# A change to a kernel

A Trainium2 kernel in raw Bass. Each change is traced through the code before it is run; then its result is given, and at the end why.

## The inputs

From the reference program:

~~~python
D_MODEL = 1024
BATCH = 1
SEQ = 512
DEPTH = 2
N_META = 16
BLOCK = 128
A_HEADS = 8
A_HEAD_DIM = 64
IDX_HEADS = 8
IDX_DIM = 64
TOPK_MAX = 256
N_BUCKETS = 32
MAX_DISTANCE = 128
B_HEADS = 4
B_QK_DIM = 128
B_V_DIM = 256
ROPE_BASE = 10000.0
C_HEADS = 16
C_HEAD_DIM = 64
D_FF = 2816
CONV_WIDTH = 3
EPS = 1e-6
A_Q = A_HEADS * A_HEAD_DIM
A_IQ = IDX_HEADS * IDX_DIM
B_QK = B_HEADS * B_QK_DIM
B_V = B_HEADS * B_V_DIM
EVEN_SPLITS = [A_Q, A_Q, A_Q, A_IQ, IDX_DIM, IDX_HEADS, B_QK, B_QK, B_V, B_V]
EVEN_IN = sum(EVEN_SPLITS)
EVEN_OUT = A_Q + B_V
C_W = C_HEADS * C_HEAD_DIM
ODD_IN = 3 * C_W
DEPTH_2 = 1
HEAD_DIM = 64
FOX_HEADS = 4
FOX_W = FOX_HEADS * HEAD_DIM
CONV_W = 256
CONV_K = 3
MLSTM_HEADS = 4
MLSTM_W = MLSTM_HEADS * HEAD_DIM
MLSTM_CHUNK = 64
SWA_Q_HEADS = 8
SWA_KV_HEADS = 2
SWA_W = SWA_Q_HEADS * HEAD_DIM
SWA_KV_W = SWA_KV_HEADS * HEAD_DIM
WINDOW = 128
Q_BLOCK = 128
REL_BUCKETS = 32
REL_MAX_DIST = 128
N_BRANCH = 4
IN_COLS = sum(SPLIT_SIZES)
def setup_inputs(seed=0):
    out = dict(first_inputs(seed))
    for name, value in second_inputs(seed + 1).items():
        if name != "x":
            out[name + "_2"] = value
    return out
def setup_inputs(seed=0):
    import zlib
    import numpy as np
    out = dict(_drawn_inputs(seed))
    spreads = {}
    factors = {'ffn_conv_b': 5.952,
     'fox_q_gain_2': 6.751,
     'fox_k_gain_2': 8.0,
     'mlstm_i_bias_2': 200.0,
     'mlstm_h_gain_2': 3.963,
     'swa_q_gain_2': 8.0,
     'swa_k_gain_2': 8.0,
     'swa_sinks_2': 171.665,
     'rel_bias_2': 2.968}
    for name, (base, spread) in spreads.items():
        noise = np.random.default_rng([zlib.crc32(name.encode()), seed]).standard_normal(out[name].shape)
        drawn = base * np.exp(spread * noise) if base else spread * noise
        out[name] = __import__('jax').numpy.asarray(drawn.astype(out[name].dtype))
    for name, factor in factors.items():
        out[name] = (out[name] * factor).astype(out[name].dtype)
    return out
~~~

## The kernel

This version passes the check below. Parts that the changes do not touch are left out, as marked.

~~~python
from contextlib import ExitStack, contextmanager
import numpy as np
import concourse.bass as bass
from concourse import mybir
F32 = mybir.dt.float32
F32R = mybir.dt.float32r
ALU = mybir.AluOpType
ACT = mybir.ActivationFunctionType
AX_X = mybir.AxisListType.X
P = 128
D = 1024
KB = D // P
META = 16
SEQ = 512
T1 = META + SEQ
# ... lines 16 to 21 left out
NEG = -1e30
CAP = 3.0e38
TAKEN = -3.4e38
TAKEN_LIMIT = -3.2e38
START = 3 * 16
LOADS_UNITS = 2
class Count:
# ... lines 29 to 35 left out
    def value(self):
        return self.n if self.i is None else self.i * self.per + self.n
# ... lines 38 to 42 left out
        self.sem, self.made, self.read = sem, Count(), {}
    def by(self, ins, k=1):
        ins.then_inc(self.sem, k)
        self.made.step(k)
# ... lines 47 to 50 left out
    def last(self, eng):
        eng.wait_ge(self.sem, self.made.value())
# ... lines 53 to 59 left out
    plan, at = {}, 0
    def add(name, units, trips=1):
# ... lines 62 to 90 left out
    at = 0
# ... lines 92 to 99 left out
CONSTS = {"ident": (0, 128), "ones": (128, 128), "causal": (256, 512), "causalT": (768, 128)}
NCONST = 896
EXTRA = {}
def lay_extra():
    at = 0
    for name, cols in (("flip", 128), ("cap", 128), ("blockones", 128), ("ntri", 128), ("nones", 128), ("rot", 128),
# ... lines 106 to 114 left out
TRI = 1360
def program(nc, xT, w_all, params, consts, extra, sinks, relb1, relb2, scratch, out):
    ctx = ExitStack()
    with ctx:
# ... lines 119 to 124 left out
        ps = ctx.enter_context(nc.psum_tensor("ps", [P, 8, 512], F32))
        X = sb("X", [P, KB, T1])
        Hh, Hl = sb("Hh", [P, KB, T1], F32R), sb("Hl", [P, KB, T1], F32R)
        YW = 10 * 512
        with nc.sbuf_tensor("Yf", [P, 2 * YW], F32) as Yf:
# ... lines 130 to 136 left out
        ARENA = 16700
        with nc.sbuf_tensor("arena_r", [P, ARENA], F32R) as arena_r:
# ... lines 139 to 146 left out
        ident, ones, causal, causalT = (const(n) for n in ("ident", "ones", "causal", "causalT"))
        class Cut:
            def __init__(self, at=0, arena=arena):
                self.at, self.arena = at, arena
                self.end = 2 * YW if arena is Yf else ARENA
            def __call__(self, words, rows=P, **dims):
                v = self.arena[0:rows, self.at:self.at + words]
                self.at += words
                assert self.at <= self.end, self.at
                if dims:
                    k = list(dims)
                    v = v.rearrange(f"p ({' '.join(k)} z) -> p {' '.join(k)} z", **dims)
                return v
# ... lines 160 to 170 left out
        y_ready = signal("y_ready")
        sq_made, sq_used, rms_sum, rms_std = (signal(n) for n in ("sq_made", "sq_used", "rms_sum", "rms_std"))
        n_hi = signal("n_hi")
        tables_landed = signal("tables_landed")
        out_stored = sem("out_stored")
        b_landed, v_written = sem("b_landed"), sem("v_written")
        sig = {n: signal(n) for n in (
            "g_conv", "g_silu", "prod_hi", "scores", "scores_read", "logits", "probs", "turned", "turn_copied",
            "pv", "pv_read", "recip", "yt", "yt_tmp", "yt_hi", "yt_lo", "cv_tmp", "cv_hi", "cv_lo", "idx",
# ... lines 180 to 186 stand in the diff
            "out_gate")}
        turn_done = [signal(f"turn_done{q}") for q in range(2)]
        turn_out = [signal(f"turn_out{q}") for q in range(2)]
        turn_count = {}
        block = ctx.enter_context(nc.Block())
        @contextmanager
        def loop(eng, trips, counts):
            with eng.Fori(0, trips) as i:
                for c, per in counts:
# ... lines 196 to 212 left out
        def pe_first(pe, units, T, before=None, both=False):
            js, ns = unit(*units[3])
            for group in [(k, units[:3]) for k in range(KB)] + [(k, units[3:]) for k in range(KB)]:
# ... lines 216 to 218 left out
                for stage, b in group[1]:
# ... lines 220 to 226 left out
                    for part, (w, x) in enumerate(((wh, Hh), (wh, Hl), (wl, Hh))):
                        for h, (c0, c1) in enumerate(halves(T)):
                            mm = pe.matmul(ps[:, 2 * j + h, 0:c1 - c0], w[:, j, k, :], x[:, k, c0:c1],
                                           start=(k == 0 and part == 0), stop=(k == KB - 1 and part == 2))
                    if k == KB - 1:
                        mm.then_inc(unit_done[j], 1)
                if k == NORM_AT and len(group[1]) == 3:
                    if before is not None:
# ... lines 235 to 238 left out
                    norm_pe(pe, T, js, both)
        def three_products(pe, bank, j, k, x, blk, first, last):
            for part, (w, x_) in enumerate(((wh, x[0]), (wh, x[1]), (wl, x[0]))):
                for h, (c0, c1) in enumerate(halves(T1)):
                    mm = pe.matmul(ps[:, bank + h, 0:c1 - c0], w[:, j, k, :], x_[:, blk, c0:c1],
                                   start=(first and part == 0), stop=(last and part == 2))
            return mm
        def woven_group(pe, u, k, bank, before, x=None, last=KB - 1):
            j, n = u % 4, u // 4 + 1
            if k == 0:
                pe.wait_ge(split_ready[j], n)
                if before is not None:
# ... lines 251 to 254 left out
        def woven_evac(v, u, bank, dst, scale=1.0):
            v.wait_ge(unit_done[u % 4], u // 4 + 1)
            o, src, r = cols(dst, T1), ps[:, bank:bank + 2, 0:264], cols(rs_view(T1), T1)
            if scale == 1.0:
                ins = v.tensor_tensor(o, src, r, ALU.mult)
            else:
                ins = v.scalar_tensor_tensor(out=o, in0=src, scalar=scale, in1=r, op0=ALU.mult, op1=ALU.mult)
# ... lines 262 to 266 left out
        def pe_units(pe, stage, T, src=None, blocks=tuple(range(KB)), groups=None, only=None, start=0, ready=None):
            sh, sl = src if src else (Hh, Hl)
            def body(i):
                for b in (range(stage.units) if only is None else only):
# ... lines 271 to 275 left out
                    for bank, (sh_, sl_), ks in gs:
                        for at, (k, blk) in enumerate(ks):
                            if ready is not None and b == 0:
                                pe.wait_ge(y_ready.sem, ready + k + 1)
                            for part, (w, x) in enumerate(((wh, sh_), (wh, sl_), (wl, sh_))):
                                for h, (c0, c1) in enumerate(halves(T)):
                                    mm = pe.matmul(ps[:, 2 * j + h + bank, 0:c1 - c0], w[:, j, k, :],
                                                   x[:, blk, c0:c1], start=(at == 0 and part == 0),
                                                   stop=(at == len(ks) - 1 and part == 2))
# ... lines 285 to 292 left out
        def evac_units(v, stage, T, dst, scale=1.0, only=None):
            r = cols(rs_view(T), T)
            for b in (range(stage.units) if only is None else only):
# ... lines 296 to 298 left out
                if scale == 1.0:
                    ins = v.tensor_tensor(o, acc(j, T), r, ALU.mult)
                else:
                    ins = v.scalar_tensor_tensor(out=o, in0=acc(j, T), scalar=scale, in1=r, op0=ALU.mult,
# ... lines 303 to 309 left out
        def split_hi(act, j, landed):
            act.wait_ge(raw_landed[j // 2], landed)
            act.activation(wh[:, j], raw[:, j // 2, :, P * (j % 2):P * (j % 2) + P], ACT.Copy).then_inc(hi_split, 1)
# ... lines 313 to 320 left out
        def evac_act(act, stage, T, dst, func, only=None):
            for b in (range(stage.units) if only is None else only):
# ... lines 323 to 336 left out
        YBLK = {T: (lambda part, T=T: part[:, 0:(KB if T == T1 else 10) * T].rearrange("p (b t) -> p b t", t=T))
                for T in (T1, T2)}
        def norm_views(T, both=False):
            cut = Cut()
            sq, total = cut(4 * T, a=4), cut(T)
            return (sq, total) + ((cut(4 * T, a=4), cut(T)) if both else ())
        def first_rs():
            return Yf[:, KB * T1:KB * T1 + T2]
        def rsqrt(act, done, dst, src, bias, scale):
            acts.by(act.activation(dst, src, ACT.Ln, bias=bias, scale=scale))
            acts.last(act)
            done.by(act.activation(dst, dst, ACT.Exp, scale=-0.5))
        def norm_pe(pe, T, j, both):
            views = norm_views(T, both)
# ... lines 351 to 353 left out
            if both:
                mm = pe.matmul(ps[:, 2 * j + 1, :], ones, views[3], start=True, stop=True)
            rms_sum.by(mm)
        def norm_act(act, stage, T, off, gain, first, then=None, both=False):
            views = norm_views(T, both)
            if stage is not None:
                act.preload_act_table_set("natural_log_exp_and_others")
            for b in range(KB):
                if stage is None and b == 2:
                    for j in (2, 3):
                        split_hi(act, j, 16)
                if stage is None:
# ... lines 366 to 370 left out
                n_hi.by(act.activation(Hh[:, b, 0:T], x, ACT.Copy, scale=param(gain, b)))
                if stage is not None:
# ... lines 373 to 376 left out
                if both:
                    ins = act.activation(views[2][:, b % 4], x, ACT.Square, scale=param("g_final", b))
# ... lines 379 to 383 left out
            if stage is None:
                rms_std.by(act.activation(cols(rs, T), acc(j, T), ACT.Sqrt, bias=eps[:, 0:1], scale=1.0 / D))
            elif both:
# ... lines 387 to 391 left out
            if then is not None:
                act.preload_act_table(then)
        def norm_dve(v, stage, T, off, gain, first, full=None, both=False):
            views = norm_views(T, both)
            for b in range(KB + 1):
                if b < KB and stage is not None:
                    residual_unit(v, stage, full or T, 0 if full else off, b // 4, b % 4)
                if b:
# ... lines 400 to 405 left out
                    for sq, total in ((views[0], views[1]), (views[2], views[3]))[:1 + both] if both else (views,):
# ... lines 407 to 410 left out
                        if both and total is views[1]:
# ... lines 412 to 416 left out
            if both:
# ... lines 418 to 424 left out
            if stage is None:
                dve.by(v.reciprocal(rs, rs))
                dve.last(v)
        def ffn_views(T):
            cut = Cut()
            return cut(2 * (T + 2), a=2), cut(2 * T, a=2), cut(2 * T, a=2), cut(2 * T, a=2)
        def ffn_act(act, l, T):
            gs, c1, sg, t = ffn_views(T)
            conv = l < 2
            for c, (m0, n) in enumerate(CHUNKS):
                st = PLAN[f"ffn{l}_up{c}"]
                counts = [(sig["prod_hi"].made, 2), (sig["g_silu"].made, 2)]
                if conv:
                    counts.append((sig["g_conv"].reader("act"), 2))
                with loop(act, n // 2, counts) as i:
# ... lines 440 to 447 left out
                    for mm in range(2):
                        j, k = unit(st, 2 + mm, i)
                        act.wait_ge(acc_free[j], k)
                        sig["prod_hi"].by(act.activation(
                            YBLK[T](Yh)[:, bass.ds(i * 2 + mm, 1), :].rearrange("p a n -> p (a n)"), t[:, mm], ACT.Copy))
# ... lines 453 to 457 left out
        def ffn_dve(v, l, T, off):
# ... lines 459 to 461 left out
            for c, (m0, n) in enumerate(CHUNKS):
# ... lines 463 to 465 left out
                if conv:
                    counts.append((sig["g_conv"].made, 2))
# ... lines 468 to 517 left out
        def turn_pe(pe, jobs, between=None, base=6, first=0):
            for n, (parts, _) in enumerate(jobs, first):
# ... lines 520 to 522 left out
                for src, col in parts:
                    p, f = src.shape
                    mm = flip_over(pe, ps[0:f, base + q, col:col + p], src)
# ... lines 526 to 528 left out
        def flip_over(pe, dst, src):
            p, f = src.shape
            if f == P and p == P:
                return pe.transpose(dst, src, ident)
            return pe.matmul(dst, src, ident[0:p, 0:p], start=True, stop=True)
# ... lines 534 to 538 left out
        def turn_copy(eng, who, jobs, scale=1.0, between=None, base=6, first=0):
            c = turn_count.setdefault(who, [0, 0])
            for n, (_, copies) in enumerate(jobs, first):
# ... lines 542 to 548 left out
                for a, (rows, bank_cols, dst) in enumerate(copies):
                    src = ps[0:rows, base + q, bank_cols[0]:bank_cols[1]]
                    if len(dst.shape) == 3:
                        src = src.rearrange("p (a b) -> p a b", a=dst.shape[1])
                    if who == "act":
                        ins = eng.activation(dst, src, ACT.Copy, scale=scale)
                    else:
                        ins = eng.tensor_scalar(dst, src, scale, None, ALU.mult)
                    if a == len(copies) - 1:
                        turn_out[q].by(ins)
        def v_jobs(vT, V, T, nb):
            jobs = []
            for s in range(-(-T // P)):
                R = min(P, T - P * s)
                for b0 in range(0, nb, 4):
                    n = min(4, nb - b0)
                    jobs.append(([(vT[:, b0 + b, P * s:P * s + R], P * b) for b in range(n)],
                                 [(R, (0, P * n), V[0:R, s, P * b0:P * (b0 + n)])]))
            return jobs
        def yturn_pe(pe, jobs, normed=None):
            for n, job in enumerate(jobs):
                if normed is not None:
# ... lines 571 to 574 left out
                for b, src in enumerate(srcs):
                    mm = flip_over(pe, ps[:, 4 + n % 2, b * src.shape[0]:(b + 1) * src.shape[0]], src)
                sig["yt"].by(mm)
            sig["yt_lo"].take(pe, "pe", min(2, len(jobs)))
        def yturn_views(n, job, T):
            nb, R = len(job["srcs"]), job["srcs"][0].shape[0]
            src = ps[:, 4 + n % 2, 0:nb * R].rearrange("p (a b) -> p a b", a=nb)
            hi, lo = (YBLK[T](y)[:, job["y0"]:job["y0"] + nb, job["c0"]:job["c0"] + R] for y in (Yh, Yl))
            return nb, R, src, hi, lo
        def yturn_act(act, jobs, T):
            for n, job in enumerate(jobs):
                nb, R, src, hi, lo = yturn_views(n, job, T)
                sig["yt"].take(act, "act")
                if "mult" in job:
                    sig["yt_tmp"].take(act, "act")
                    src = job["tmp"][:, n % 2, 0:nb * R].rearrange("p (a b) -> p a b", a=nb)
                sig["yt_hi"].by(act.activation(hi, src, ACT.Copy))
        def yturn_dve(v, jobs, T):
            for n, job in enumerate(jobs):
                nb, R, src, hi, lo = yturn_views(n, job, T)
                sig["yt"].take(v, "dve")
                if "mult" in job:
                    for b, (gain, other) in enumerate(job["mult"]):
                        ins = v.scalar_tensor_tensor(out=job["tmp"][:, n % 2, b * R:(b + 1) * R],
                                                     in0=src[:, b], scalar=gain, in1=other, op0=ALU.mult,
                                                     op1=ALU.mult)
                    sig["yt_tmp"].by(ins)
                    src = job["tmp"][:, n % 2, 0:nb * R].rearrange("p (a b) -> p a b", a=nb)
                    sig["yt_tmp"].last(v)
                sig["yt_hi"].take(v, "dve")
                sig["yt_lo"].by(v.tensor_tensor(lo, src, hi.bitcast(F32), ALU.subtract))
        def attn_columns(small):
            return [small[:, 4 * a:4 * a + 4] for a in range(6)]
        def attn_pe(pe, cases, L, PT):
            N = len(cases)
            for n in range(N + 3):
                if n < N:
                    c = cases[n]
# ... lines 613 to 617 left out
                    sig["scores"].by(mm)
                if 0 <= n - 2 < N:
                    m, c = n - 2, cases[n - 2]
                    sig["probs"].take(pe, "pe")
                    for a, (c0, nk, _) in enumerate(c["tiles"]):
                        mm = flip_over(pe, ps[0:nk, 4 + m % 2, a * c["R"]:(a + 1) * c["R"]],
                                       L[0:c["R"], m % 3, c0:c0 + nk])
                    sig["turned"].by(mm)
                if n >= 3:
                    m, c = n - 3, cases[n - 3]
# ... lines 628 to 630 left out
                    for a, (c0, nk, val) in enumerate(c["tiles"]):
                        mm = pe.matmul(ps[0:c["R"], 6 + m % 2, 0:64], PT[0:nk, m % 2, a * c["R"]:(a + 1) * c["R"]],
                                       val, start=(a == 0), stop=(a == len(c["tiles"]) - 1))
# ... lines 634 to 636 left out
        def attn_act(act, cases, L, PT, small):
            N = len(cases)
            mx, nm, sm, es, den, rc = attn_columns(small)
            for n in range(N + 3):
                if n < N:
                    c, a = cases[n], n % 4
                    R, K = c["R"], c["K"]
                    sig["logits"].take(act, "act")
                    if c.get("sink") is not None:
                        act.activation(es[0:R, a:a + 1], c["sink"], ACT.Exp, bias=nm[0:R, a:a + 1])
                    lg = L[0:R, n % 3, 0:K]
                    sig["probs"].by(act.activation(lg, lg, ACT.Exp, bias=nm[0:R, a:a + 1],
                                                   accum_out=sm[0:R, a:a + 1]))
                if 0 <= n - 2 < N:
                    m, c = n - 2, cases[n - 2]
                    R = c["R"]
                    sig["turned"].take(act, "act")
                    full = sum(1 for _, nk, _ in c["tiles"] if nk == P)
                    pieces = [(P, 0, full * R)] if full else []
                    if full < len(c["tiles"]):
                        pieces.append((c["tiles"][-1][1], full * R, (full + 1) * R))
                    for rows, c0, c1 in pieces:
                        ins = act.activation(PT[0:rows, m % 2, c0:c1], ps[0:rows, 4 + m % 2, c0:c1], ACT.Copy)
                    sig["turn_copied"].by(ins)
                if n >= 3:
                    m, c, a = n - 3, cases[n - 3], (n - 3) % 4
# ... lines 663 to 665 left out
                    sig["pv_read"].by(act.activation(c["out"], ps[0:R, 6 + m % 2, 0:64], ACT.Copy,
                                                     scale=rc[0:R, a:a + 1]))
        def attn_dve(v, cases, L, PT, small, between=None):
            N = len(cases)
            mx, nm, sm, es, den, rc = attn_columns(small)
            for n in range(N + 3):
                if n < N:
                    c, a = cases[n], n % 4
                    R, K = c["R"], c["K"]
                    sig["scores"].take(v, "dve")
                    if n >= 3:
                        sig["turned"].take(v, "dve")
                    lg = L[0:R, n % 3, 0:K]
                    if c["mask"] is None:
                        (bank, c0, c1, at, bias), = c["adds"]
                        sig["scores_read"].by(v.tensor_tensor_reduce(
                            out=lg, in0=ps[0:R, 2 * (n % 2) + bank, c0:c1], in1=bias, scale=1.0, scalar=-3.4e38,
                            op0=ALU.add, op1=ALU.max, accum_out=mx[0:R, a:a + 1]))
                        sig["scores_read"].last(v)
                    else:
                        for x, (bank, c0, c1, at, bias) in enumerate(c["adds"]):
                            src, dst = ps[0:R, 2 * (n % 2) + bank, c0:c1], L[0:R, n % 3, at:at + c1 - c0]
                            if bias.shape[1] == 1:
                                ins = v.tensor_scalar(dst, src, bias, None, ALU.add)
                            else:
                                ins = v.tensor_tensor(dst, src, bias, ALU.add)
                        sig["scores_read"].by(ins)
                        sig["scores_read"].last(v)
                        dve.by(v.tensor_tensor_reduce(out=lg, in0=lg, in1=c["mask"], scale=1.0, scalar=-3.4e38,
                                                      op0=ALU.add, op1=ALU.max, accum_out=mx[0:R, a:a + 1]))
                        dve.last(v)
                    if c.get("sink") is not None:
                        ins = v.tensor_scalar(nm[0:R, a:a + 1], mx[0:R, a:a + 1], c["sink"], -1.0, ALU.max, ALU.mult)
                    else:
                        ins = v.tensor_scalar(nm[0:R, a:a + 1], mx[0:R, a:a + 1], -1.0, None, ALU.mult)
# ... lines 701 to 703 left out
                if n >= 3:
                    m, c, a = n - 3, cases[n - 3], (n - 3) % 4
# ... lines 706 to 710 left out
                    if c.get("sink") is not None:
# ... lines 712 to 723 left out
        def tables_store(act, which, cut_views):
            vec = cut_views[2]
            sig["v_made"].take(act, "act")
            sig["v_copied"].by(act.activation(vec, ps[0:8, 7, 0:384], ACT.Copy))
# ... lines 728 to 735 left out
        def tables_copy(act, cut_views):
            sig["tb_made"].take(act, "act")
            sig["tb_copied"].by(act.activation(cut_views[5], ps[:, 0:4, :].rearrange("p a b -> p (a b)"), ACT.Copy))
        def tables_split(v, hi, lo):
            sig["tb_copied"].take(v, "dve")
            sig["tb_lo"].by(v.tensor_tensor(lo, ps[:, 0:4, :].rearrange("p a b -> p (a b)"), hi.bitcast(F32),
                                            ALU.subtract))
        def tables_dve(v, cut_views):
            sig["memset_done"].by(v.memset(cut_views[0][32:33], NEG))
# ... lines 745 to 749 left out
        def tables_flip(pe, which, cut_views):
# ... lines 751 to 754 left out
            sig["tb_made"].by(mm)
        S_BANK, F_BANK, T_BANK, O_AT, M_AT_BANK = 0, 4, 2, 6, 7
        def both(bank):
            return ps[:, bank:bank + 2, :].rearrange("p a b -> p (a b)")
        def pairs_views(cut, tail):
            L, PT = cut(4 * T1, a=2, h=2), cut(2 * 640, h=2)
            D, small = tail(4 * P, a=2, h=2), tail(16)
            mx, nm, sm, rc = (small[:, 4 * a:4 * a + 4].rearrange("p (a h) -> p a h", a=2) for a in range(4))
            return dict(L=L, PT=PT, D=D, mx=mx, nm=nm, sm=sm, rc=rc)
        def pairs_pe(pe, cases, p, done=0, fill=None):
            N = len(cases)
            for n in range(N + 2):
                if fill:
                    fill(n)
# ... lines 769 to 775 stand in the diff
                if 0 <= n - 2 < N:
                    m, c = n - 2, cases[n - 2]
                    R = c["R"]
                    pe.wait_ge(sig["p_copied"].sem, done + m + 1)
                    if m:
                        pe.wait_ge(sig["p_lo"].sem, done + m)
                    for a, (c0, nk, turned, copied, vals) in enumerate(c["tiles"]):
                        for hh in range(2):
                            mm = pe.matmul(ps[64 * hh:64 * hh + 64, O_AT, 0:R], vals[hh], copied[hh], start=(a == 0),
                                           stop=(a == len(c["tiles"]) - 1), skip_group_check=True)
                    sig["p_av"].by(mm)
                if 0 <= n - 1 < N:
                    m, c = n - 1, cases[n - 1]
                    R = c["R"]
                    pe.wait_ge(sig["p_diag"].sem, done + m + 1)
                    for hh in range(2):
                        for c0, nk, turned, copied, vals in c["tiles"]:
                            mm = pe.matmul(turned[hh], p["L"][0:R, m % 2, hh, c0:c0 + nk],
                                           p["D"][0:R, m % 2, hh, 0:R], start=True, stop=True)
                    sig["p_turned"].by(mm)
        def pairs_act(act, cases, p, done=0, fill=None):
            N = len(cases)
            for n in range(N + 2):
                if fill:
                    fill(n)
                if n < N:
# ... lines 802 to 810 stand in the diff
                    m, c = n - 2, cases[n - 2]
                    yb, q0 = c["y"]
                    act.wait_ge(sig["p_av"].sem, done + m + 1)
                    sig["p_hi"].by(act.activation(c["yh"], ps[:, O_AT, 0:c["R"]], ACT.Copy))
                if 0 <= n - 1 < N:
                    m, c = n - 1, cases[n - 1]
                    act.wait_ge(sig["p_turned"].sem, done + m + 1)
                    for dst, src in c["copies"]:
                        ins = act.activation(dst, src, ACT.Copy)
                    sig["p_copied"].by(ins)
        def pairs_dve(v, cases, p, done=0, fill=None, between=None):
            N = len(cases)
            for n in range(N + 2):
                if fill:
                    fill(n)
                if n < N:
                    c, a = cases[n], n % 2
                    R, K = c["R"], c["K"]
# ... lines 829 to 839 stand in the diff
                        between(n)
                    v.wait_ge(sig["p_exp"].sem, done + n + 1)
                    dve.by(v.reciprocal(p["rc"][0:R, a], p["sm"][0:R, a]))
                    dve.last(v)
                    for hh in range(2):
                        ins = v.tensor_scalar(p["D"][0:R, a, hh, 0:R], ident[0:R, 0:R], p["rc"][0:R, a, hh:hh + 1],
                                              None, ALU.mult)
                    sig["p_diag"].by(ins)
                if 0 <= n - 2 < N:
                    m, c = n - 2, cases[n - 2]
                    v.wait_ge(sig["p_hi"].sem, done + m + 1)
                    sig["p_lo"].by(v.tensor_tensor(c["yl"], ps[:, O_AT, 0:c["R"]], c["yh"].bitcast(F32),
                                                   ALU.subtract))
        def dsa_views():
            cut = Cut()
            iq, ikk = cut(4 * T1, b=4), cut(T1)
            w = Cut()
            rq, rk = w(2 * T1, b=2), w(2 * T1, b=2)
            at = cut.at
            rvT = cut(4 * T1, b=4)
            hank = Cut(at)(2048)
            at = cut.at
            V = cut(5 * 512, t=5)
            w = Cut(at)
            onehot, vec, flip = w(384, rows=33), w(384, rows=8), w(128)
            relu = Cut(at)(4 * 512, a=2, h=2)
            A = cut(1344)
            at = cut.at
            tail = Cut(YW + KB * T1, Yf)
            p = pairs_views(cut, tail)
            w = Cut(at)
            vT, iwT = w(4 * T1, b=4), w(T1, rows=8)
            cap = tail(P)
            split = Cut(cut.at, arena_r)
            TBh, TBl, ident_r = split(2048), split(2048), split(P)
# ... lines 875 to 887 stand in the diff
            return a[64 * (h % 2):64 * (h % 2) + 64, h // 2, c0:c1]
        QTILE = [(0, META)] + [(META + P * i, META + P * i + P) for i in range(4)]
        def dsa_cases(d):
            cases = []
# ... lines 892 to 898 stand in the diff
                            bank = S_BANK + hh if i < 4 or hh == 0 else F_BANK
# ... lines 900 to 907 stand in the diff
                                scores.append((sc[0:R, P * i:K], ql, head(d["k"], h, 0, META), i in (0, 4)))
                            for TB in (d["TBh"], d["TBl"]):
                                if part == 2 and i:
                                    w = min(2, i) * P
                                    scores.append((sc[0:R, P * i - w:P * i], one, TB[:, h, 2 * P - w:2 * P], False))
                                if part == 3 and i < 2:
                                    a = (P, P - META)[i]
                                    scores.append((sc[0:R, P * i:K], one, TB[0:R, h, a:a + META], False))
                    for s in range(i):
                        tiles.append((P * s, P, [ps[:, T_BANK + hh, P * s:P * s + R] for hh in range(2)],
                                      [d["p"]["PT"][:, hh, P * s:P * s + R] for hh in range(2)],
                                      [d["V"][:, s + 1, P * b + 64 * hh:P * b + 64 * hh + 64] for hh in range(2)]))
                    meta = [ps[0:META, M_AT_BANK, P * hh:P * hh + R] for hh in range(2)]
                    tiles.append((P * i, META, meta, [d["PTm"][:, hh, 0:R] for hh in range(2)],
                                  [d["V"][0:META, 0, P * b + 64 * hh:P * b + 64 * hh + 64] for hh in range(2)]))
                    turned = ps[0:META, M_AT_BANK, 0:2 * P].rearrange("p (h c) -> p h c", h=2)
# ... lines 924 to 931 stand in the diff
            iw = [(d["iwT"][:, QTILE[i][0]:QTILE[i][1]], 8 * (i - 1)) for i in range(1, 5)]
            return [(iw, [(P, (0, 32), d["iwt"])])]
        def dsa_v_jobs(d):
            return [([(d["vT"][:, b, q0:q1], P * b) for b in range(4)], [(q1 - q0, (0, 512), d["V"][0:q1 - q0, i])])
                    for i, (q0, q1) in enumerate(QTILE)]
        AFILL = PLAN["a_v"].first
        BFILL = PLAN["b_v0"].first
        TICKS = 12 * KB
        INDEX = {12 + 4 * m: m for m in range(16)}
        VTURN = {78 + 3 * n: n for n in range(5)}
        def a_bank(u):
            return F_BANK + 2 * (u % 2)
        def dsa_pe(pe):
# ... lines 945 to 947 left out
            for tick in range(TICKS):
# ... lines 949 to 952 left out
                if tick == 10:
                    sig["tb_lo"].take(pe, "pe")
                    turn_pe(pe, dsa_turns(d), base=0)
                if tick in INDEX:
# ... lines 957 to 962 left out
                    for hh in range(2):
                        mm = pe.matmul(ps[:, 2 * (m % 2) + hh, 0:P * i], head(d["iq"], 2 * b + hh, *QTILE[i]),
                                       d["ikk"][64 * hh:64 * hh + 64, META:META + P * i], start=True, stop=True)
                    sig["idx"].by(mm)
                if tick in VTURN:
                    if VTURN[tick] == 0:
                        pe.wait_ge(sig["idx_relu"].sem, 16)
                    turn_pe(pe, [dsa_v_jobs(d)[VTURN[tick]]], base=0, first=VTURN[tick])
                woven_group(pe, u, tick % KB, a_bank(u), u - 2 if u >= AFILL + 2 else u - 4)
            turned_all(pe, "pe")
            def fill(n):
                if n < 16:
# ... lines 975 to 980 stand in the diff
                    pe.wait_ge(acc_free[(BFILL + 7) % 4], (BFILL + 7) // 4 + 1)
            pairs_pe(pe, dsa_cases(d), d["p"], 0, fill)
        def dsa_act(act):
            d = dsa_views()
            split_after(act, PLAN["a_iq"], range(4))
            a = EXTRA["cap"][0]
            act.dma_start(d["cap"], extra[:, a:a + P]).then_inc(tables_landed.sem, 16)
            split_after(act, PLAN["a_small"], range(2))
            for tick in range(TICKS):
                if tick == 4:
                    tables_copy(act, d["tables"])
# ... lines 992 to 997 stand in the diff
                    m = INDEX[tick]
                    i = m // 4 + 1
                    act.wait_ge(sig["idx"].sem, m + 1)
                    if m >= 2:
                        act.wait_ge(sig["idx_added"].sem, 2 * (m - 1))
                    sig["idx_relu"].by(act.activation(d["relu"][:, m % 2, :, 0:P * i],
                                                      ps[:, 2 * (m % 2):2 * (m % 2) + 2, 0:P * i], ACT.Relu))
                if tick in VTURN:
                    act.wait_ge(sig["idx_added"].sem, 32)
# ... lines 1007 to 1010 left out
        def dsa_dve(v):
# ... lines 1012 to 1016 left out
            v.tensor_tensor(cols(d["iwT"], T1), ps[0:8, 2 * j:2 * j + 2, 0:264], cols(rs_view(T1)[0:8], T1),
                            ALU.mult).then_inc(acc_free[j], 1)
            ROUNDS = (KEEP - META) // 8
            def top_k(i, r0, r1):
                rest = d["masks"][i][:, 0:P * i]
                if r0 == 0:
                    diag = rest[:, P * (i - 1):P * i]
                    dve.by(v.tensor_tensor(diag, diag, d["cap"], ALU.min))
                    dve.last(v)
                for _ in range(r0, r1):
                    dve.by(v.max(d["m8"], rest))
                    dve.last(v)
# ... lines 1029 to 1040 stand in the diff
                    tables_split(v, *d["TBhl"])
                    v.wait_ge(tables_landed.sem, 16)
                if tick == 10:
                    turn_copy(v, "dve", dsa_turns(d), base=0)
                    turned_all(v, "dve")
                if tick in INDEX:
                    m = INDEX[tick]
                    i, b = m // 4 + 1, m % 4
                    A = d["masks"][i][:, 0:P * i]
                    v.wait_ge(sig["idx_relu"].sem, m + 1)
                    for hh in range(2):
                        r, w = d["relu"][:, m % 2, hh, 0:P * i], d["iwt"][:, i - 1, 2 * b + hh:2 * b + hh + 1]
# ... lines 1053 to 1071 left out
            made = [(d["rvT"], b) for b in range(4)] + [(d["rq"], 0), (d["rq"], 1), (d["rk"], 0), (d["rk"], 1)]
            def fill(n):
                if n % 2 and n < 16:
                    a, b = made[n // 2]
                    woven_evac(v, BFILL + n // 2, F_BANK, a[:, b, :])
            pairs_dve(v, dsa_cases(d), d["p"], 0, fill, lambda n: n < 7 and top_k(4, 2 * n, 2 * n + 2))
        def ret_views():
            cut = Cut()
            q, k = cut(2 * T1, b=2), cut(2 * T1, b=2)
            st, mv, sd = cut(6), cut(20, a=10), cut(10)
            cut = Cut(5 * T1)
            at = cut.at
            AT = cut(2 * TRI, b=2)
            vT = Cut(at)(4 * T1, b=4)
            V, G = cut(5 * 512, t=5), cut(4 * T1, b=4)
            at = cut.at
            O = cut(5 * 512, t=5)
            rt = Cut(at)(2 * T1, a=2)
            decay, cos, sin, rot = cut(2 * T1, b=2), cut(T1), cut(T1), cut(P)
            tmp = cut(1024, a=2)
            return dict(q=q, k=k, qk=(q, k), AT=AT, vT=vT, V=V, G=G, O=O, rt=rt, decay=decay, cos=cos, sin=sin,
# ... lines 1093 to 1096 left out
        def ret_ys(d, g):
            return [dict(srcs=[d["O"][0:min(P, T1 - P * t), t, P * b:P * b + P] for b in range(4)], y0=4 * g, c0=P * t,
# ... lines 1099 to 1104 left out
        def ret_pe(pe, g):
            d = ret_views()
            if g == 0:
                pe.wait_ge(sig["p_logits"].sem, 20)
# ... lines 1109 to 1135 left out
            turn_pe(pe, v_jobs(d["vT"], d["V"], T1, 4))
# ... lines 1137 to 1144 left out
            for n, (hh, t, R) in enumerate(RET_OUTS):
                if n >= 2:
                    sig["ret_copied"].take(pe, "pe")
                for s in range(t + 1):
                    a = TILE_AT[s] + P * (t - s)
                    mm = pe.matmul(ps[0:R, 4 + n % 2, 0:256], d["AT"][0:KEYTILE[s][1], hh, a:a + R],
                                   d["V"][0:KEYTILE[s][1], s, 256 * hh:256 * hh + 256], start=(s == 0), stop=(s == t))
# ... lines 1152 to 1154 left out
        def ret_act(act, g):
# ... lines 1156 to 1166 left out
            turn_copy(act, "act", v_jobs(d["vT"], d["V"], T1, 4))
            for n, (hh, t, R) in enumerate(RET_OUTS):
                sig["ret_o"].take(act, "act")
                sig["ret_copied"].by(act.activation(d["O"][0:R, t, 256 * hh:256 * hh + 256],
                                                    ps[0:R, 4 + n % 2, 0:256], ACT.Copy))
            sig["ret_var"].take(act, "act")
            sig["ret_std"].by(act.activation(d["sd"], d["mv"][:, :, 1], ACT.Sqrt, bias=eps[:, 0:1]))
            yturn_act(act, ret_ys(d, g), T1)
        def ret_dve(v, g):
# ... lines 1176 to 1192 left out
            if g:
                evac_units(v, PLAN["b_v1"], T1, d["vT"])
# ... lines 1195 to 1197 left out
            turn_copy(v, "dve", v_jobs(d["vT"], d["V"], T1, 4))
# ... lines 1199 to 1225 left out
        def stick_views():
            cut = Cut()
            V = cut(5 * 1024, t=5)
            at = cut.at
            L, E, A = cut(2 * TRI, h=2), cut(4 * 432, a=2, h=2), cut(4 * 432, a=2, h=2)
            vT = Cut(at)(8 * T1, b=8)
            ntri, nones, mask = cut(P), cut(P), cut(288)
            split = Cut(cut.at, arena_r)
            mask_r, ident_r = split(288), split(P)
            return dict(V=V, L=L, E=E, A=A, vT=vT, ntri=ntri, nones=nones, mask=mask, mask_r=mask_r, ident_r=ident_r)
# ... lines 1236 to 1264 left out
        def stick_z(pe, d, n):
# ... lines 1266 to 1273 left out
            if STEP_MASK[x]:
                m0, m1 = STEP_MASK[x]
                for hh in range(2):
                    pe.matmul(ps[:, bank + hh, 0:m1 - m0], d["ident_r"], d["mask_r"][:, m0:m1], start=True, stop=True)
            for s, c0, c1, at in STEP_PARTS[x]:
                R = KEYTILE[s][1]
                for hh in range(2):
                    r = slice(64 * hh, 64 * hh + 64)
                    mm = pe.matmul(ps[0:R, bank + hh, at:at + c1 - c0], k[r, P * s:P * s + R], q[r, c0:c1],
                                   start=STEP_MASK[x] is None, stop=True, skip_group_check=True)
            sig["z_made"].by(mm)
        def stick_cum(pe, d, m):
# ... lines 1286 to 1290 left out
            for hh in range(2):
                for s, c0, c1, at in STEP_PARTS[x]:
                    R = KEYTILE[s][1]
                    def add(tri, s2, lo):
                        rows, a = KEYTILE[s2][1], L_AT[s2] - P * s2
                        return pe.matmul(ps[0:R, bank + hh, at + lo - c0:at + c1 - c0], d[tri][0:rows, 0:R],
                                         d["L"][0:rows, hh, a + lo:a + c1], start=False, stop=True,
# ... lines 1298 to 1303 left out
        def stick_av(pe, d, m):
# ... lines 1305 to 1308 left out
            for s, c0, c1, at in STEP_PARTS[x]:
                R = KEYTILE[s][1]
                for h, (h0, h1) in enumerate(halves(T1)):
                    lo, hi = max(c0, h0), min(c1, h1)
                    if lo < hi:
                        for hh in range(2):
                            mm = pe.matmul(ps[64 * hh:64 * hh + 64, O_BANK + h, lo - h0:hi - h0],
                                           d["V"][0:R, s, P * b + 64 * hh:P * b + 64 * hh + 64],
                                           d["A"][0:R, m % 2, hh, at + lo - c0:at + hi - c0],
# ... lines 1318 to 1331 left out
        def stick_pe(pe):
# ... lines 1333 to 1340 left out
            turn_pe(pe, v_jobs(d["vT"], d["V"], T1, 8), lambda n: after[n] and stick_group(pe, *after[n]))
# ... lines 1342 to 1367 left out
        def stick_act(act):
# ... lines 1369 to 1375 left out
            turn_copy(act, "act", v_jobs(d["vT"], d["V"], T1, 8),
                      between=lambda n: n == 5 and split_after(act, CQK, (0,)))
            act.wait_ge(tables_landed.sem, 16 + 128 + 48)
            act.activation(d["ident_r"], ident, ACT.Copy)
            sig["mask_ready"].by(act.activation(d["mask_r"], d["mask"], ACT.Copy))
            split_after(act, CQK, (1,))
            for n in range(STEPS + 2):
                if n < STEPS:
# ... lines 1384 to 1391 left out
                    acts.by(act.activation(e, e, ACT.Exp, scale=-1.0))
                    acts.last(act)
                    sig["z_log"].by(act.activation(e, e, ACT.Ln, bias=1.0))
                if 0 <= n - 1 < STEPS:
# ... lines 1396 to 1400 left out
                    sig["a_exp"].by(act.activation(d["A"][:, m % 2, :, 0:w], ps[:, bank:bank + 2, 0:w], ACT.Exp))
# ... lines 1402 to 1410 left out
        def stick_dve(v):
            d = stick_views()
            L = d["L"]
# ... lines 1414 to 1492 left out
        def fox_views():
            cut = Cut()
            vT, V = cut(2 * T2, b=2), cut(4 * 256, t=4)
# ... lines 1496 to 1500 left out
            L = cut(3 * T2, a=3)
            at = cut.at
            PT = cut(2 * 512, a=2)
# ... lines 1504 to 1513 left out
        def fox_cases(d):
            return [dict(R=P, K=P * (t + 1), adds=[(0, 0, P * (t + 1), 0, d["NC"][:, h, 0:P * (t + 1)])],
                         mask=causal[:, 512 - P * (t + 1):512],
                         qk=[(head(d["q"], h, P * t, P * t + P), head(d["k"], h, 0, P * (t + 1)), 0, 0)],
                         tiles=[(P * s, P, d["V"][:, s, 64 * h:64 * h + 64]) for s in range(t + 1)],
# ... lines 1519 to 1641 left out
        def mlstm_views():
# ... lines 1643 to 1645 left out
            vT = Cut(at)(2 * T2, b=2)
            V = cut(4 * 4 * 65, t=4, h=4)
# ... lines 1648 to 1768 left out
        def swa_views():
            cut = Cut()
            q, k = cut(4 * T2, b=4), cut(2 * T2, b=2)
            V, TB = cut(4 * P, t=4), cut(2048)
# ... lines 1773 to 1776 left out
            L, PT, small = cut(3 * 256, a=3), cut(2 * 256, a=2), cut(28)
# ... lines 1778 to 1787 left out
        def swa_cases(d):
            cases = []
            for t in range(4):
                for h in range(8):
                    k0 = max(t - 1, 0) * P
                    K = P * (t + 1) - k0
                    po = 64 * (h % 2)
                    cases.append(dict(
# ... lines 1796 to 1798 left out
                        tiles=[(P * a, P, d["V"][:, k0 // P + a, 64 * (h // 4):64 * (h // 4) + 64])
# ... lines 1800 to 1910 left out
        def _(sp):
# ... lines 1912 to 1931 left out
            sp.dma_start(blocks[:, 0:4], X[:, 0:4, META:META + T2]).then_inc(out_stored, 16)
            for b in range(4):
                j, n = unit(last, b, 1)
                sp.wait_ge(acc_free[j], n)
                sp.dma_start(blocks[:, 4 + b], X[:, 4 + b, META:META + T2]).then_inc(out_stored, 16)
# ... lines 1937 to 2029 left out
        at = table[name][0]
# ... lines 2031 to 2063 left out
    at = [0]
# ... lines 2065 to 2116 left out
        at = PARAMS[name][0]
# ... lines 2118 to 2127 left out
    for name, src in (("fq", "fox_q_gain_2"), ("fk", "fox_k_gain_2"), ("sq", "swa_q_gain_2"), ("sk", "swa_k_gain_2")):
# ... lines 2129 to 2152 left out
~~~

## The check

Each version is built for the chip and then run in the instruction-level simulator with its race detector on. The run must end, and the outputs must be finite and agree with the reference within bounds. A version can fail by a data race, a semaphore race, a deadlock, NaN or inf, wrong values, a read of memory that it has not written, or a refusal by the build. The simulator fills memory that was never written with NaN and refuses most reads of bytes that still belong to an earlier tile. The race detector takes semaphore waits and drains, with what follows from them, as order. Queue order serves between TensorE's matmuls and transposes, except in the row-tile case below; on another engine it does not order a compute instruction's write after an earlier compute instruction's read, whatever the distance. It also counts as data races, when nothing orders them, two engines on one PSUM bank and 32-partition quadrant, reads included; two matmuls from different row tiles of one tiling mode into one bank and quadrant; and two Pool instructions in which different Q7 cores both read or both write the same 16 partitions, the cores being counted from each operand's start partition. A wait on an engine's compute instruction covers its earlier compute instructions. Most reads of SBUF or PSUM bytes last written under another tensor's name are refused, padding included.

## Change 1, to the kernel above

~~~diff
--- before.py
+++ after.py
@@ -180,7 +180,7 @@
             "idx_relu", "idx_added", "z_made", "z_log", "alone_made", "alone_summed", "z_exp", "l_made", "l_sums", "mask_ready", "cum",
             "a_diag", "a_exp", "oT_copied", "oT_hi", "oT_lo", "rot_made", "rot_done", "ret_s", "ret_a", "ret_o",
             "ret_copied", "ret_var", "ret_std", "hn_sq", "hn_sum", "hn_std", "hn_done", "v_made", "v_copied",
-            "tb_made", "tb_copied", "tb_lo", "p_scores", "p_logits", "p_exp", "p_diag", "p_turned", "p_copied", "p_av",
+            "tb_made", "tb_copied", "tb_lo", "mask_made", "p_scores", "p_logits", "p_exp", "p_diag", "p_turned", "p_copied", "p_av",
             "p_hi", "p_lo", "row_log", "row_scan", "bc_made", "bc_copied", "m_w", "m_wd", "m_s", "m_a",
             "m_o", "m_read", "m_ss", "m_std", "mg_sum", "mg_hi", "memset_done", "stage_dve", "o_used",
             "ret_norm", "row_done", "gain_both", "rs_first", "rs_mean", "rs_second", "gate_act", "row_bias",
@@ -769,7 +769,7 @@
                 if n < N:
                     c = cases[n]
                     if n:
-                        pe.wait_ge(sig["p_logits"].sem, done + n)
+                        pe.wait_ge(sig["p_exp"].sem, done + n)
                     for dst, l, r, start in c["scores"]:
                         mm = pe.matmul(dst, l, r, start=start, stop=True, skip_group_check=True)
                     sig["p_scores"].by(mm)
@@ -802,9 +802,11 @@
                     c, a = cases[n], n % 2
                     R, K = c["R"], c["K"]
                     act.wait_ge(sig["p_logits"].sem, done + n + 1)
+                    if n >= 2:
+                        act.wait_ge(sig["p_turned"].sem, done + n - 1)
                     for hh in range(2):
                         lg = p["L"][0:R, a, hh, 0:K]
-                        ins = act.activation(lg, lg, ACT.Exp, bias=p["nm"][0:R, a, hh:hh + 1],
+                        ins = act.activation(lg, c["src"][:, hh], ACT.Exp, bias=p["nm"][0:R, a, hh:hh + 1],
                                              accum_out=p["sm"][0:R, a, hh:hh + 1])
                     sig["p_exp"].by(ins)
                 if 0 <= n - 2 < N:
@@ -829,11 +831,7 @@
                     v.wait_ge(sig["p_scores"].sem, done + n + 1)
                     if n >= 2:
                         v.wait_ge(sig["p_turned"].sem, done + n - 1)
-                    for hh in range(2):
-                        ins = v.tensor_tensor_reduce(
-                            out=p["L"][0:R, a, hh, 0:K], in0=c["src"][hh], in1=c["add"][hh], scale=1.0,
-                            scalar=-3.4e38, op0=ALU.add, op1=ALU.max, accum_out=p["mx"][0:R, a, hh:hh + 1])
-                    dve.by(ins)
+                    dve.by(v.tensor_reduce(p["mx"][0:R, a], c["src"], AX_X, ALU.max))
                     dve.last(v)
                     sig["p_logits"].by(v.tensor_scalar(p["nm"][0:R, a], p["mx"][0:R, a], -1.0, None, ALU.mult))
                     if between:
@@ -875,13 +873,16 @@
             cut = Cut(split.at)
             iwt, m8, rel = cut(32, t=4), cut(8), cut(8, rows=33)
             PTm = cut(2 * P, rows=16, h=2)
-            masks = [None]
+            mask0 = Cut(cut.at, arena_r)(META)
+            masks, masks_r = [None], [mask0[0:META]]
+            A_r = Cut(7312, arena_r)(1344)
             for i in range(1, 5):
                 a = sum(P * x + META for x in range(1, i))
                 masks.append(A[:, a:a + P * i + META])
+                masks_r.append(A_r[:, a:a + P * i + META])
             heads = lambda t: t.rearrange("p (h c) -> p h c", h=8)
             return dict(q=YBLK[T1](Yf[:, 0:YW])[:, 4:8], k=YBLK[T1](Yf[:, YW:2 * YW])[:, 4:8], iq=iq, ikk=ikk, rq=rq,
-                        rk=rk, rvT=rvT, V=V, relu=relu, masks=masks, p=p, vT=vT, iwT=iwT, cap=cap, TBh=heads(TBh),
+                        rk=rk, rvT=rvT, V=V, relu=relu, masks=masks, masks_r=masks_r, p=p, vT=vT, iwT=iwT, cap=cap, TBh=heads(TBh),
                         TBl=heads(TBl), TBhl=(TBh, TBl), ident_r=ident_r, iwt=iwt, m8=m8, PTm=PTm,
                         tables=(rel, onehot, vec, hank, flip, TBh))
         def head(a, h, c0, c1):
@@ -892,7 +893,7 @@
             for i, (q0, q1) in enumerate(QTILE):
                 R, K = q1 - q0, P * i + META
                 for b in range(4):
-                    scores, src, tiles = [], [], []
+                    scores, tiles = [], []
                     for part in range(4):
                         for hh in range(2):
                             h = 2 * b + hh
@@ -900,8 +901,6 @@
                             sc = both(bank) if i == 4 else ps[:, bank, :]
                             ql = head(d["q"], h, q0, q1)
                             one = d["ident_r"][0:R, 0:R]
-                            if part == 0:
-                                src.append(sc[0:R, 0:K])
                             if part == 0 and i:
                                 scores.append((sc[0:R, 0:P * i], ql, head(d["k"], h, META, META + P * i), True))
                             if part == 1:
@@ -924,8 +923,15 @@
                     copies = [(d["PTm"][:, :, 0:R], turned[:, :, 0:R])]
                     if i:
                         copies.insert(0, (d["p"]["PT"][:, :, 0:P * i], ps[:, T_BANK:T_BANK + 2, 0:P * i]))
-                    add = causal[0:META, 384:384 + META] if i == 0 else d["masks"][i]
-                    cases.append(dict(R=R, K=K, scores=scores, src=src, add=[add, add], tiles=tiles, copies=copies,
+                    for hh in range(2):
+                        sc = both(S_BANK + hh if i < 4 or hh == 0 else F_BANK)
+                        for lo, hi in ((0, min(K, 512)), (512, K)):
+                            if lo < hi:
+                                scores.append((sc[0:R, lo:hi], d["ident_r"][0:R, 0:R], d["masks_r"][i][:, lo:hi],
+                                               False))
+                    src = ps.rearrange("p (a b) c -> p a (b c)", a=2) if i == 4 else ps[:, S_BANK:S_BANK + 2, :]
+                    src = src[0:R, :, 0:K]
+                    cases.append(dict(R=R, K=K, scores=scores, src=src, tiles=tiles, copies=copies,
                                       yh=YBLK[T1](Yh)[:, b, q0:q1], yl=YBLK[T1](Yl)[:, b, q0:q1], y=(b, q0)))
             return cases
         def dsa_turns(d):
@@ -975,6 +981,8 @@
                     u = BFILL + n // 2
                     for k in range(4 * (n % 2), 4 * (n % 2) + 4):
                         woven_group(pe, u, k, F_BANK, u - 1 if n >= 2 else u - 2)
+                if n % 4 == 0 and 4 <= n <= 16:
+                    pe.wait_ge(sig["mask_made"].sem, n // 4)
                 if n == 0:
                     pe.wait_ge(acc_free[(BFILL - 1) % 4], (BFILL - 1) // 4 + 1)
                 if n == 16:
@@ -992,6 +1000,7 @@
                     act.preload_act_table_set("natural_log_exp_and_others")
                     act.wait_ge(cst_landed, 16)
                     act.activation(d["ident_r"], ident, ACT.Copy)
+                    act.activation(d["masks_r"][0], causal[0:META, 384:384 + META], ACT.Copy)
                 if tick == 10:
                     turn_copy(act, "act", dsa_turns(d), 8 ** -0.5 * 64 ** -0.5, base=0)
                 if tick in INDEX:
@@ -1029,12 +1038,15 @@
                     dve.by(v.match_replace(rest, d["m8"], rest, TAKEN))
                     dve.last(v)
                 if r1 == ROUNDS:
-                    dve.by(v.tensor_scalar(rest, rest, TAKEN_LIMIT, NEG, ALU.is_gt, ALU.mult))
+                    rest_r = d["masks_r"][i][:, 0:P * i]
                     dve.by(v.memset(d["masks"][i][:, P * i:P * i + META], 0.0))
-                    dve.last(v)
                     if i == 1:
-                        dve.by(v.tensor_tensor(rest, rest, causal[:, 384:512], ALU.add))
+                        dve.by(v.tensor_scalar(rest, rest, TAKEN_LIMIT, NEG, ALU.is_gt, ALU.mult))
                         dve.last(v)
+                        ins = v.tensor_tensor(rest_r, rest, causal[:, 384:512], ALU.add)
+                    else:
+                        ins = v.tensor_scalar(rest_r, rest, TAKEN_LIMIT, NEG, ALU.is_gt, ALU.mult)
+                    sig["mask_made"].by(ins)
             dst = [(d["vT"], 1.0), (d["q"], 64 ** -0.5), (d["k"], 1.0)]
             for tick in range(TICKS):
                 if tick == 4:
~~~

### Trace

1. The hunks, in order.
- `sig` gains the signal `mask_made`.
- `pairs_pe` waits on `p_exp` instead of `p_logits` before the scores of case n.
- `pairs_act` adds a wait on `p_turned`, and Exp reads `c["src"][:, hh]` in PSUM and writes `L`.
- `pairs_dve` replaces two `tensor_tensor_reduce` with one `tensor_reduce` from PSUM into `mx`.
- `dsa_views` adds `mask0`, `A_r = Cut(7312, arena_r)(1344)` and `masks_r`.
- `dsa_cases` drops `add`, adds mask matmuls from `ident_r` and `masks_r[i]`, and makes `src` one view of both heads.
- `dsa_pe` `fill` waits on `mask_made` at n = 4, 8, 12, 16.
- `dsa_act` copies `causal` into `masks_r[0]` at tick 4.
- `top_k` writes the final mask to `rest_r` and signals `mask_made`. The memset of the 16 meta columns stays on `d["masks"]`.

2. Is 7312 the true offset of `A`? `iq` takes 4*528 = 2112 words and `ikk` 528, giving 2640. `rvT` takes 2112, giving 4752. `V` takes 2560, giving 7312. `A` ends at 8656. The mask widths 144+272+400+528 make 1344. `A_r` and `A` cover the same words.

3. Does `mask0` fit? `L` takes 2112 from 8656 to 10768 and `PT` 1280 to 12048. `TBh` and `TBl` reach 16144, and `ident_r` 16272. `iwt`, `m8` and `rel` end at 16320, `PTm` at 16576, and `mask0` at 16592, under 16700. Closed by `ARENA = 16700`.

4. PE against the PSUM readers. At n = 1, PE waits for `p_exp` 1, so both Exps of case 0 have read banks 0 and 1. Exp 0 waited for `p_logits` 1, which follows the `tensor_reduce` through `dve.last(v)`. At n = 10 and n = 19 the counts are 10 and 19, with the same chain. DVE reads case n only after `p_scores` n+1, and those scores follow `p_exp` n, so DVE and ACT do not share the score banks in time.

5. Can this circle? ACT trip n waits for `p_turned` n-1, which PE posts in its trip n-1 after `p_diag` n-1. DVE posts that in its trip n-2, after `p_exp` n-1. PE trip n needs `p_exp` n, from ACT trip n-1. At n = 2, ACT needs `p_turned` 1, made in PE trip 1 from `p_diag` 1. All point backwards, so there is no cycle. The same wait protects `L[:, n % 2]`: case n-2's PE reads are finished before Exp writes that slot.

6. After the last case `ret_pe` first waits for `p_logits` 20, while Exp 19 reads PSUM later. Could PE overwrite banks 0, 1, 4 or 5 early? In trip 20 of `pairs_pe`, m = 19, PE waits for `p_diag` 20. DVE makes that after `v.wait_ge(sig["p_exp"].sem, done + n + 1)` with value 20. Closed by that pair.

7. The `src` view. For i < 4 it is banks 0 and 1, K at most 400. For i = 4, `(a b)` with a = 2 gives banks 0-3 and 4-7, and columns 0:528 are banks 0-1 and 4-5. The scores go to `both(0)` and `both(F_BANK)` with `F_BANK` = 4. They agree.
The fills use banks 4 and 5 only up to n = 15, and PE waits on `acc_free` at n = 16.

8. The accumulation. For i = 4 the mask matmul is cut at 512, giving 0:512 and 512:528, one bank each. For i = 0 it covers 0:16 after the meta scores started with True. The mask matmuls have start False and come last, onto columns whose bits are set, so they add. Per the Trainium skill's page on PSUM, a matmul without `first_mm` adds where the bit is set. -1e30, or a sum of two such values, stays finite and Exp gives 0. Columns selected get 0.

9. Counts of `mask_made`. Case n = 4 is i = 1 and waits for 1; n = 8, 12 and 16 wait for 2, 3 and 4. `between` runs `top_k(4, 2*n, 2*n + 2)` for n = 0 to 6, so the fourth mask depends on nothing of case 16. The calls for i = 1 to 3 are in lines left out. `ins` is issued after the memset, and a wait on an engine's compute instruction covers its earlier compute instructions, so the time order of memset and matmul holds.

10. Which name writes what the mask matmul reads? The moving operand is `d["masks_r"][i][:, lo:hi]` over the full K = P*i + META. For i = 1 that is words 7312 to 7456 of `arena_r`. Columns 0:128 are last written by `ins = v.tensor_tensor(rest_r, rest, causal[:, 384:512], ALU.add)`, under `arena_r`.
Columns 128:144 are last written by `dve.by(v.memset(d["masks"][i][:, P * i:P * i + META], 0.0))`. `masks` comes from `A = cut(1344)` with `cut = Cut()`, whose arena is `arena`.

11. Are `arena` and `arena_r` perhaps one tensor through a bitcast? `with nc.sbuf_tensor("arena_r", [P, ARENA], F32R) as arena_r:` opens a scoped tensor, and lines 139 to 146, where `arena` is made, are left out. The printed users keep the two apart: `ident_r`, `mask_r` and `TBh` are written by ACT through `arena_r` before matmuls read them, and `tables_split` reads `hi.bitcast(F32)` from the `arena_r` view rather than an `arena` view. `Cut(cut.at, arena_r)` also advances past words of the same arena, so both lie on the same bytes under two names.

12. So case 4's mask matmul reads 16 columns whose last writer has another tensor's name. The check refuses such a read. The data would be right, since zero is zero in both types. For i = 2 and 3 the columns 256:272 and 384:400 have the same state; for i = 4 the second piece, 512:528, is wholly memset data. Nothing rewrites them through `masks_r`: `rest_r` stops at P*i.

13. The opposite direction: `rest` is read by DVE under `arena` after `match_replace` wrote it there, and the in-place write under `arena_r` comes afterwards. For i = 1 the `tensor_scalar` still writes `rest`, then `dve.last(v)`. Clean. `masks_r[0]` is written by ACT and read under the same name, clean as well. No printed reader uses `masks[i]` under `arena` after the last write.

14. Weighing. Waits, banks, offsets and space close. The one fault is the meta columns: written as `arena` by memset and read as `arena_r` by the mask matmul, first met at case 4 on every schedule. A builder refusal of an unrounded float32r operand is possible for the same bytes; the Trainium skill does not say. The forecast is a refused read of another tensor's bytes, resting on `arena` being a separate tensor.

Verdict before the run: it reads memory that it has not written, or goes out of bounds (chance of passing: 22 in 100).

### Result

The version read memory that it had not written, or went out of bounds.

~~~text
RuntimeError: Attempt to read data for sbuf tensor arena_r (id: 18) accessed memory that's potentially conflicting with
  - arena (line 120, 
~~~

## Trying a fix

Steps 10 to 12 found it: the message's reader `arena_r` is the mask matmul, and `arena` is the name under which the memset wrote columns P * i to P * i + META. The message is cut after "line 120". The repair here is to write those zeros through `masks_r`.

~~~diff
--- before.py
+++ after.py
@@ -1040,5 +1040,6 @@
                 if r1 == ROUNDS:
                     rest_r = d["masks_r"][i][:, 0:P * i]
-                    dve.by(v.memset(d["masks"][i][:, P * i:P * i + META], 0.0))
+                    dve.by(v.tensor_scalar(d["masks_r"][i][:, P * i:P * i + META], ident[:, 0:META], 0.0, None,
+                                           ALU.mult))
                     if i == 1:
                         dve.by(v.tensor_scalar(rest, rest, TAKEN_LIMIT, NEG, ALU.is_gt, ALU.mult))
~~~

All K columns that each mask matmul reads are now last written through `arena_r`, with exact zeros from the finite `ident`. The instruction stays ahead of the one that posts `mask_made`, and the `dve` count is unchanged, as is the space. The remaining risk is a fault hidden until now: the strided `src` of cases 16 to 19 beside PE's writes to banks 2 and 3, or a later overwrite of the masks. Passing is likelier than not. Chance of passing: 73 in 100.

The patched version passed the check.

The run confirms that every column the mask matmul reads now has its last writer under `arena_r`; neither feared fault, the strided `src` or a later overwrite, was reported. The patched version was not run on a chip. The same words get the same zeros at the same point, so the patch changes no value: it only quiets the check, by meeting its naming rule. It adds no wait and gives up no part of the change.

## Why change 1 failed

The rule is the check's own: most reads of SBUF or PSUM bytes last written under another tensor's name are refused, the mask matmul's included, even where the value is right. Before the change these lines were safe because `tensor_tensor_reduce` read `d["masks"][i]` through `add`, under the name `arena` that the memset wrote.

Only the checker objects. A zero has the same bits under both names, and the matmul waits on `mask_made`, whose instruction follows the memset on VectorE, where a wait covers earlier instructions. The chip was not run.

The trace in hindsight. The forecast was right. Step 10 decided it, by separating the columns written through `rest_r` from the meta columns written through `masks`; step 12 drew the refusal. Both hold.

Step 11 rested on left-out lines for `arena` and `arena_r` being two tensors; the message settles that. Step 9 also leans on unprinted values: `KEEP`, and so `ROUNDS`, is not shown, and neither are the `top_k` calls for i = 1 to 3. The patched version's pass supports those counts.

Step 14's doubt about a builder refusal is closed for the failing version, which was built and reached the read. Case 4 as the first meeting remains likely, as the message names no case.

To carry over. When an operand moves to a second named tensor over the same bytes, check every column range it reads, padding columns included, for a last writer under the new name. A matmul's read that takes in columns last written by a memset under the old name is refused by this check even when their value is right.
